# A change to a kernel

A Trainium2 kernel in Tile. Each change is traced through the code before it is run; then its result is given, and at the end why.

## The inputs

From the reference program:

~~~python
D_MODEL = 2048
BATCH = 1
SEQ = 512
DEPTH = 1
DEC_BATCH = 1
DEC_SEQ = 64
PAST_LEN = 512
CHUNK = 64
N_HEADS = 8
HEAD_DIM = 128
ATTN_W = N_HEADS * HEAD_DIM
CONV_GROUPS = 8
CONV_CH = D_MODEL - ATTN_W
CONV_WIDTH = 3
IN_COLS = 3 * ATTN_W + 3 * CONV_CH
D_FF = ((8 * D_MODEL + 3 * 256 - 1) // (3 * 256)) * 256
QBLOCK = 128
EPS = 1e-6
kernel_name = "stick_breaking_shortconv_hybrid_stream_step"
_drawn_inputs = setup_inputs
def setup_inputs(seed: int = 0) -> dict:
    key = jax.random.key(seed)
    ks = jax.random.split(key, 20)
    f32 = jnp.float32
    nrm = lambda k, shape, s: jax.random.normal(k, shape, f32) * s
    return {
        "x_prompt": nrm(ks[0], (BATCH, SEQ, D_MODEL), 1.0),
        "x_sample": nrm(ks[1], (DEC_BATCH, DEC_SEQ, D_MODEL), 1.0),
        "cache_k": nrm(ks[2], (DEPTH, DEC_BATCH, PAST_LEN, N_HEADS, HEAD_DIM), 1.0),
        "cache_v": nrm(ks[3], (DEPTH, DEC_BATCH, PAST_LEN, N_HEADS, HEAD_DIM), 1.0),
        "state_conv": nrm(ks[4], (DEPTH, DEC_BATCH, CONV_WIDTH - 1, CONV_CH), 1.0),
        "g_norm1": 1.0 + nrm(ks[5], (DEPTH, D_MODEL), 0.01),
        "w_in": nrm(ks[6], (DEPTH, D_MODEL, IN_COLS), D_MODEL ** -0.5),
        "g_q": 1.0 + nrm(ks[7], (DEPTH, HEAD_DIM), 0.01),
        "g_k": 1.0 + nrm(ks[8], (DEPTH, HEAD_DIM), 0.01),
        "conv_w": nrm(ks[9], (DEPTH, CONV_WIDTH, CONV_CH), CONV_WIDTH ** -0.5),
        "g_attn_out": 1.0 + nrm(ks[10], (DEPTH, ATTN_W), 0.01),
        "g_conv_out": 1.0 + nrm(ks[11], (DEPTH, CONV_CH), 0.01),
        "w_out": nrm(ks[12], (DEPTH, D_MODEL, D_MODEL), D_MODEL ** -0.5),
        "g_norm2": 1.0 + nrm(ks[13], (DEPTH, D_MODEL), 0.01),
        "w_gate": nrm(ks[14], (DEPTH, D_MODEL, D_FF), D_MODEL ** -0.5),
        "w_up": nrm(ks[15], (DEPTH, D_MODEL, D_FF), D_MODEL ** -0.5),
        "w_down": nrm(ks[16], (DEPTH, D_FF, D_MODEL), D_FF ** -0.5),
    }
def setup_inputs(seed=0):
    import zlib
    import numpy as np
    out = dict(_drawn_inputs(seed))
    spreads = {}
    factors = {'g_norm1': 3.739,
     'g_q': 8.0,
     'g_k': 5.404,
     'g_attn_out': 47.129,
     'g_conv_out': 43.536,
     'g_norm2': 31.593,
     'state_conv': 3.977}
    for name, (base, spread) in spreads.items():
        noise = np.random.default_rng([zlib.crc32(name.encode()), seed]).standard_normal(out[name].shape)
        drawn = base * np.exp(spread * noise) if base else spread * noise
        out[name] = __import__('jax').numpy.asarray(drawn.astype(out[name].dtype))
    for name, factor in factors.items():
        out[name] = (out[name] * factor).astype(out[name].dtype)
    return out
~~~

## The kernel

This version passes the check below. Parts that the changes do not touch are left out, as marked.

~~~python
import heapq
import math
from contextlib import ExitStack
import concourse.bass as bass
import concourse.tile as tile
from concourse import mybir
from concourse.masks import make_identity
from concourse._compat import with_exitstack
F32 = mybir.dt.float32
F32R = mybir.dt.float32r
AF = mybir.ActivationFunctionType
ALU = mybir.AluOpType
PSUM = bass.MemoryType.PSUM
P = 128
TP = 512
TS = 64
T = TP + TS
HALF = T // 2
# ... lines 19 to 23 left out
NG = 8
# ... lines 25 to 31 left out
NP = KD // 2
NFP = NFF // 2
DC = D // 256
# ... lines 35 to 44 left out
def down_calls():
    done, calls, gone = [0] * DC, [], 0
    for d, a, b in DOWN:
        assert done[d] == a and b <= gone + SLOTS
        done[d] = b
        calls.append([p + SLOTS for p in range(gone, min(done)) if p + SLOTS < NFP])
        gone = min(done)
    assert gone == NFP
# ... lines 53 to 80 left out
):
# ... lines 82 to 92 left out
    rpool = ctx.enter_context(tc.tile_pool(name="rpool", bufs=1, side="left"))
    tmp = ctx.enter_context(tc.tile_pool(name="tmp", bufs=2, side="left"))
# ... lines 95 to 98 left out
    acon = tc.alloc_tile_pool(name="acon", bufs=1, side="left")
# ... lines 100 to 121 left out
    UNITS = [(kind, fp, 0, NP) for fp in range(1, NFP) for kind in ("gate", "up")]
# ... lines 123 to 129 left out
        src, nk, ncol = specs[i]
# ... lines 131 to 138 left out
    def weight_parts(raw, hi, lo, a, b, lo_eng):
        nc.scalar.copy(out=hi[:, a:b], in_=raw[:, a:b])
        lo_eng.tensor_tensor(out=lo[:, a:b], in0=raw[:, a:b], in1=hi[:, a:b].bitcast(F32), op=ALU.subtract)
# ... lines 142 to 175 left out
    def split(hi, lo, src, lo_eng=None):
        nc.scalar.copy(out=hi, in_=src)
        (lo_eng or nc.vector).tensor_tensor(out=lo, in0=src, in1=hi.bitcast(F32), op=ALU.subtract)
    def parts(name):
        t = tmp.tile([P, 2, HALF], F32R, tag="hl", name=name)
# ... lines 181 to 201 left out
    nc.vector.tensor_scalar(out=mneg, in0=m01, scalar1=-NEG, scalar2=NEG, op0=ALU.mult, op1=ALU.add)
# ... lines 203 to 207 left out
    nc.vector.tensor_scalar(out=sneg, in0=s01, scalar1=-NEG, scalar2=NEG, op0=ALU.mult, op1=ALU.add)
    ps_z = tc.alloc_tile_pool(name="ps_z", bufs=1, space=PSUM)
    def misc(name):
        return ps_z.tile([P, 512], F32, tag="misc", name=name, bufs=2)
# ... lines 212 to 224 left out
    def turn_vectors():
        ps = misc("ps_vec")
# ... lines 227 to 239 left out
    apool = tc.alloc_tile_pool(name="apool", bufs=1, side="left")
# ... lines 241 to 246 left out
    R1 = rpool.tile([P, T], F32, tag="R", name="R1", bufs=2)
    XCH = ((0, 1), (1, 2), (2, 4), (4, 6), (6, 8), (8, 12), (12, 16))
    SCH = ((0, 4), (4, 8), (8, 16))
    ssx = rpool.tile([P, 5, len(XCH)], F32, name="ssx")
# ... lines 251 to 262 left out
    def turn_samples(c):
        k0, k1 = SCH[c]
        pss = misc(f"psx_s{c}")
# ... lines 266 to 268 left out
    def turn_x(kt, c, k, sc, pss):
        psx = ps_z.tile([P, 512], F32, tag=f"z{kt % 3}", name=f"psx{kt}")
# ... lines 271 to 274 left out
        elif kt < KD - 1:
            st = hpool.tile([P, T], F32, tag="st", name=f"st{kt}", bufs=7)
        else:
            st = rpool.tile([P, T], F32, tag="R", name=f"st{kt}", bufs=2)
# ... lines 279 to 282 left out
        st = st.rearrange("p (i t) -> p i t", i=2)
# ... lines 284 to 288 left out
        nc.vector.scalar_tensor_tensor(out=lo, in0=st, scalar=g1c[:, kt : kt + 1], in1=hi.bitcast(F32),
                                       op0=ALU.mult, op1=ALU.subtract)
    squares = [(c, i) for c in range(len(XCH)) for i in range(4)] + [(c, 4) for c in range(len(SCH))]
    def square(c, i):
        src = xin[c][:, i, :] if i < 4 else xsn[c]
# ... lines 294 to 302 left out
    with tc.manual_schedule(engines={mybir.EngineType.Activation, mybir.EngineType.DVE, mybir.EngineType.SP}):
        raw, raw3, src = weight_raw(0)
# ... lines 305 to 327 left out
        for kt in range(KD + LAG):
# ... lines 329 to 338 left out
            if kt == 0:
                psg = misc("ps_g1")
# ... lines 341 to 349 left out
            if kt == 16:
                nc.vector.tensor_tensor(out=lo1[:, :1024], in0=raws[1][:, :1024], in1=hi1[:, :1024].bitcast(F32),
                                        op=ALU.subtract)
                weight_parts(raws[1], hi1, lo1, 1024, 2048, nc.vector)
            if kt >= 4 and not (kt >= 9 and kt % 2) and kt != 14 and squares and XCH[squares[0][0]][1] <= kt:
                square(*squares.pop(0))
# ... lines 356 to 359 left out
        while squares:
            square(*squares.pop(0))
        nc.sync.dma_start(out=xt_dram[KD - 1], in_=stores[0][1])
        turn_vectors()
        ssr = rpool.tile([P, 5], F32, name="ssr")
        nc.vector.reduce_sum(out=ssr, in_=ssx, axis=mybir.AxisListType.X)
        nc.vector.tensor_scalar(out=ssr, in0=ssr, scalar1=1.0 / D, scalar2=EPS, op0=ALU.mult, op1=ALU.add)
        rst = rpool.tile([P, 5], F32, name="rst")
        nc.gpsimd.tensor_tensor(out=rst, in0=ssr, in1=nhalf, op=ALU.pow)
    def row_scale():
        psr = misc("ps_r1")
        psr2 = misc("ps_r1s")
# ... lines 372 to 378 left out
    def rsqrt_mean(dst, src, n, width, ms=None, t=None):
        if ms is None:
            ms = tmp.tile([P, HALF], F32, tag="ms", name="ms", bufs=1)[:, :width]
            t = tmp.tile([P, HALF], F32, tag="t", name="t", bufs=1)[:, :width]
        y = tmp.tile([P, HALF], F32, tag="y", name="y")[:, :width]
        nc.vector.tensor_scalar(out=ms, in0=src, scalar1=1.0 / n, scalar2=EPS, op0=ALU.mult, op1=ALU.add)
# ... lines 385 to 388 left out
        nc.vector.scalar_tensor_tensor(out=dst, in0=t, scalar=1.5, in1=y, op0=ALU.add, op1=ALU.mult)
    def channel_sums(src_hi, src_lo, a, b, name):
        ps = misc(name)[:, : b - a]
# ... lines 392 to 407 left out
    def project(evac, banks=(None, None), defer=None, then=None):
# ... lines 409 to 411 left out
        for bank, (a, b) in zip(banks, HALVES):
            if bank:
                ps = ps_z.tile([P, 512], F32, tag=bank, name="pjz")[:, :HALF]
# ... lines 415 to 421 left out
    def add_squares(acc, src, first):
        if first:
            nc.scalar.activation(out=acc, in_=src, func=AF.Square)
        else:
            sq = tmp.tile([P, HALF], F32, tag="sq", name="sqm")
            nc.scalar.activation(out=sq, in_=src, func=AF.Square)
            nc.gpsimd.tensor_tensor(out=acc, in0=acc, in1=sq, op=ALU.add)
    turns = {}
    def put_mix(g, i, src, gcol, acc, first):
        turns["mx"] = turns.get("mx", 0) + 1
        if "mx" in bt and turns["mx"] % 3 == 0:
            t = bt["mx"]
        else:
            t = tmp.tile([P, 2, HALF], F32R, tag="hl", name="mx")
        nc.scalar.activation(out=t[:, 0], in_=src, func=AF.Copy, scale=gcol)
        add_squares(acc, src, first)
        nc.vector.scalar_tensor_tensor(out=t[:, 1], in0=src, scalar=gcol, in1=t[:, 0].bitcast(F32),
                                       op0=ALU.mult, op1=ALU.subtract)
        nc.gpsimd.dma_start(out=mix_dram[i, g].rearrange("f p t -> p f t"), in_=t.bitcast(F32))
    def head_forms():
# ... lines 442 to 449 left out
        for k in range(NH // 2):
# ... lines 451 to 457 left out
            def put(f, src, lo_eng):
                t = bt["stage"][:, turn[0] % NP]
# ... lines 460 to 465 left out
            for f, out, a, b in ((5, b11, b12, b11), (7, b12, b12, b22), (6, b22, b22, b11), (4, b21, b21, b22)):
                nc.gpsimd.tensor_tensor(out=out, in0=a, in1=b, op=ALU.subtract)
# ... lines 468 to 470 left out
            if k == 1:
                bt["raw"] = apool.tile([P, 2048], F32, tag="oa", name="raw_c")
# ... lines 473 to 475 left out
    def group_scale(acc, dst, rows_of):
        four = cpool.tile([P, 2, 2, HALF], F32R, tag="uc", name="sqg")
        for i, (a, b) in enumerate(HALVES):
# ... lines 479 to 482 left out
            ms, t = (tmp.tile([P, HALF], F32, tag=tag, name=tag + "g") for tag in ("r", "sq"))
            rsqrt_mean(dst[:, a:b], ss, 8 * P, HALF, ms, t)
            yield rows_of
    acc_a = rpool.tile([P, T], F32, tag="R", name="acc_a", bufs=2)
    def x_sums():
# ... lines 488 to 490 left out
        stt, tt = nc.vector.scalar_tensor_tensor, nc.vector.tensor_tensor
# ... lines 492 to 495 left out
        for j in range(NP):
# ... lines 497 to 502 left out
            stt(out=b11, in0=b12, scalar=ge, in1=b11, op0=ALU.mult, op1=ALU.subtract)
            yield 8
            stt(out=b12, in0=b12, scalar=ge, in1=b22, op0=ALU.mult, op1=ALU.subtract)
# ... lines 506 to 508 left out
            tt(out=b22, in0=b22, in1=b11, op=ALU.subtract)
            yield 8
            stt(out=b21, in0=b21, scalar=go, in1=b22, op0=ALU.mult, op1=ALU.subtract)
# ... lines 512 to 517 left out
    def norm_evac(name, gcol, dst_f, dst_hi, dst_lo, first, after=None):
        E = t1.tile([P, T], F32, tag="E", name=f"E{name}", bufs=2)
        def rest(a, b, sh, sl):
# ... lines 521 to 524 left out
            r = tmp.tile([P, HALF], F32, tag="r", name="r")
# ... lines 526 to 532 left out
        def evac(ps, a, b):
            nc.vector.tensor_tensor(out=E[:, a:b], in0=ps, in1=R1[:, a:b], op=ALU.mult)
            sq = tmp.tile([P, HALF], F32, tag="sq", name="sq")
# ... lines 536 to 540 left out
    def to_tokens(src, name, dst):
        pa = misc(f"{name}a")
# ... lines 543 to 546 left out
        pb = misc(f"{name}b")
        nc.tensor.transpose(pb[:, :P], src[:, T - P : T], ident)
        nc.scalar.copy(out=dst[:, 4, :], in_=pb[:, :P])
    def softplus(dst, ps, scratch):
# ... lines 551 to 553 left out
        nc.vector.scalar_tensor_tensor(out=dst, in0=ps, scalar=0.0, in1=scratch, op0=ALU.max, op1=ALU.add)
    kw = dict(start=False, skip_group_check=True)
    def attend(h, st):
        yield 15 + (9 if h == 0 else 0)
        qf, qh, ql, kf, kh, kl, kcT, cV = (st[n] for n in ("qf", "qh", "ql", "kf", "kh", "kl", "kcT", "cV"))
        z = [ps_z.tile([P, 512], F32, tag=f"z{i}", name=f"z{i}") for i in range(3)]
# ... lines 560 to 573 left out
        for b in (2, 1, 0):
# ... lines 575 to 582 left out
            if b == 2:
                nc.gpsimd.tensor_tensor(out=pb[2][:, P:], in0=pb[2][:, P:], in1=pb[3], op=ALU.add)
# ... lines 585 to 587 left out
            if b == 1:
                nc.gpsimd.tensor_tensor(out=pb[1][:, P:], in0=pb[1][:, P:], in1=pb[2], op=ALU.add)
# ... lines 590 to 592 left out
        zs = misc("zs")
# ... lines 594 to 603 left out
        def weights(b):
            for i in ((2, 3) if b == 2 else (b,)):
                nc.vector.scalar_tensor_tensor(out=zb[i][:, :P], in0=zb[i][:, :P], scalar=0.0, in1=mneg,
                                               op0=ALU.min, op1=ALU.add)
# ... lines 608 to 629 left out
        po = misc("po")
# ... lines 631 to 643 left out
        for b in (2, 1, 0):
            nc.gpsimd.tensor_tensor(out=sums[:, b * TS : (b + 1) * TS], in0=sums[:, (b + 1) * TS : (b + 2) * TS],
                                    in1=sp[:, (b + 1) * TS : (b + 2) * TS], op=ALU.add)
        split(sh, sl, sp)
        yield 18
        cz = misc("cz")
# ... lines 650 to 655 left out
        nc.vector.tensor_tensor(out=ws[:, TS:], in0=cz[:, :320], in1=zc, op=ALU.add)
        nc.vector.scalar_tensor_tensor(out=ws[:, 320:], in0=ws[:, 320:], scalar=0.0, in1=sneg,
                                       op0=ALU.min, op1=ALU.add)
        nc.scalar.activation(out=ws[:, TS:], in_=ws[:, TS:], func=AF.Exp)
        yield 16
        os_ = misc("os")
# ... lines 662 to 668 left out
    def values(h, st, Ev):
# ... lines 670 to 677 left out
        st.update(vtok=vtok, vh=vh, vl=vl)
    def keys_cached(st, lag):
        yield lag
        kc = misc("kc")
# ... lines 682 to 686 left out
        st = {}
# ... lines 688 to 718 left out
    head_mode.close()
    cstate = rpool.tile([P, 2, 2, NG], F32, name="cstate")
    bt = {}
    def open_b():
        pipe.flush()
        t1.release()
        bt["pool"] = bpool = tc.alloc_tile_pool(name="bpool", bufs=1, reuse_waits="tile", side="left")
        bt["stage"] = bpool.tile([P, NP, 2, HALF], F32R, tag="t3", name="hf")
        for q in (1, 2):
            load_sum(q)
        bt["acc"] = acon.tile([P, T], F32, tag="ac", name="acc_c")
        pipe.spawn(head_forms(), 2)
    def load_sum(q):
        t = bt[q] = bt["pool"].tile([P, NP, 2, HALF], F32R, tag=f"t{q}", name=f"xs_t{q}")
        nc.sync.dma_start(out=t.bitcast(F32), in_=xs_dram[q].rearrange("j f p t -> p j f t"))
    def open_units():
        cx = apool.tile([P, 1024 + UW + 2 * HALF], F32, tag="ob", name="cx")
        bt["mx"] = cx[:, 1024 + UW :].rearrange("p (f t) -> p f t", t=HALF).bitcast(F32R)
        bt["s1"] = cx[:, :1024].rearrange("p (j c) -> p j c", c=P)
        bt["c"] = cx[:, 1024 : 1024 + UW - 2]
    uc = cpool.tile([P, UC], F32, tag="uc", name="uc")
    u = uc[:, :UW]
    def taps(g):
        return bt["c"] if g % 2 and g >= STD else uc[:, UW + 4 : 2 * UW + 2]
    def begin_u(g):
        nc.gpsimd.memset(u[:, 0:2], 0.0)
        for r in range(2):
            nc.gpsimd.tensor_copy(u[:, TP + 2 + r : TP + 3 + r], col("st", r * NG + g))
    def put_u(a, b, x, y):
        e = min(b, TP)
        nc.vector.tensor_tensor(out=u[:, a + 2 : e + 2], in0=x[:, : e - a], in1=y[:, : e - a], op=ALU.mult)
        if b > TP:
            nc.vector.tensor_tensor(out=u[:, TP + 4 :], in0=x[:, e - a :], in1=y[:, e - a :], op=ALU.mult)
    def end_u(g):
        nc.gpsimd.tensor_copy(cstate[:, 0, :, g], u[:, TP : TP + 2])
        nc.gpsimd.tensor_copy(cstate[:, 1, :, g], u[:, UW - 2 : UW])
        c = taps(g)
        nc.scalar.activation(out=c, in_=u[:, 0 : UW - 2], func=AF.Copy, scale=col("cw", g))
        for r in (1, 2):
            nc.vector.scalar_tensor_tensor(out=c, in0=u[:, r : UW - 2 + r], scalar=col("cw", r * NG + g), in1=c,
                                           op0=ALU.mult, op1=ALU.add)
    def put_o(g, i, t):
        a, b = HALVES[i]
        c, e = taps(g), min(b, TP)
        nc.vector.tensor_tensor(out=t[:, : e - a], in0=t[:, : e - a], in1=c[:, a:e], op=ALU.mult)
        if b > TP:
            nc.vector.tensor_tensor(out=t[:, e - a :], in0=t[:, e - a :], in1=c[:, TP + 2 :], op=ALU.mult)
        put_mix(g, i, t, col("gc", g), bt["acc"][:, a:b], g == 0)
    def conv_group(g):
        gates = []
        def evac_gc(ps, a, b):
            t = tmp.tile([P, HALF], F32, tag="sq", name="gcr")
            nc.vector.tensor_tensor(out=t, in0=ps, in1=R1[:, a:b], op=ALU.mult)
            nc.vector.tensor_tensor(out=t, in0=t, in1=R1[:, a:b], op=ALU.mult)
            gates.append(t)
        project(evac_gc)
        begin_u(g)
        project(lambda ps, a, b: put_u(a, b, ps, gates[a // HALF]),
                then=(lambda: call_columns(range(2))) if g == STD - 1 else None)
        def evac_gb(ps, a, b):
            if not bt:
                open_b()
            if a == 0:
                end_u(g)
            t = tmp.tile([P, HALF], F32, tag="y", name="gbr")
            nc.vector.tensor_tensor(out=t, in0=ps, in1=R1[:, a:b], op=ALU.mult)
            put_o(g, a // HALF, t)
        if g == STD - 1:
            for p_ in (1, 2):
                conv_prepare(0, p_)
        project(evac_gb)
    CU = [x for g in range(STD, NG, 2) for x in (("u", g), ("u", g + 1), ("b", g))]
    NCU = len(CU)
    CU += [("o", d) for d in range(DC)]
    cstart = [3 * AW + CW, 3 * AW + 2 * CW, 3 * AW, 3 * AW + P]
    cfree, cregion, cst, coper = [], {}, {}, {}
    cwanted = [(n, c) for n in range(NCU) for c in range(2)] + [(n, None) for n in range(NCU, len(CU))]
    cturn = [0]
    def call_columns(gone):
        cfree.extend(gone)
        while cwanted:
            n, c = cwanted[0]
            place = [q for q in cfree if c is not None or q < 2][:1]
            if not place:
                return
            cwanted.pop(0)
            q = place[0]
            cfree.remove(q)
            raw = bt["raw"] if q == 2 else raw_tile["A"][:, q, :]
            if c is None:
                d = CU[n][1]
                nc.sync.dma_start(out=raw.rearrange("p (k c) -> p k c", c=2 * P),
                                  in_=w_out[:AW, 2 * d * P : 2 * (d + 1) * P].rearrange("(k p) c -> p k c", p=P))
                v = raw.rearrange("p (j s h c) -> p j s h c", s=2, h=2, c=P)
                for c in range(2):
                    cregion[n, c] = q, v[:, :, 0, c, :], v[:, :, 1, c, :]
            else:
                c0 = cstart[c + 2 * (CU[n][0] == "b")] + CU[n][1] * P
                nc.sync.dma_start(out=raw.rearrange("p (k c) -> p k c", c=P),
                                  in_=w_in[:, c0 : c0 + P].rearrange("(k p) c -> p k c", p=P))
                v = raw.rearrange("p (j s c) -> p j s c", s=2, c=P)
# ... lines 820 to 848 stand in the diff
                call_columns([q])
    ft = {}
    def conv_frames(n, p_, j):
        if n >= NCU:
            t = ft[p_][:, j]
            return t[:, 0, :], t[:, 1, :]
        if p_ in (5, 6, 7, 4):
            q = {5: 0, 6: 1, 7: 2, 4: 3}[p_]
            t = bt[q][:, j] if q else xt[j][:, 0, 1]
            return t[:, 0, :], t[:, 1, :]
        return x_two(2 * j + (p_ > 1), int(p_ == 3))
    def conv_multiply(ps, n, p_, start):
        whl, m = coper.pop((n, p_)), NP if n < NCU else NH // 2
        for j in range(m):
            xh, xl = conv_frames(n, p_, j)
            for q, (w_, x_) in enumerate(((0, xh), (1, xh), (0, xl))):
                mm(ps, whl[:, w_, j, :], x_, start=(start and j == 0 and q == 0), stop=(j == m - 1 and q == 2),
                   skip_group_check=True)
            pipe.tick()
    def conv_run(n, p_):
        st, (kind, g) = cst[n], CU[n]
        def kept(tag):
            t = tmp.tile([P, HALF], F32, tag=tag, name="part", bufs=None if tag == "r" else 1)
            nc.scalar.copy(out=t, in_=st["y"])
            return t
        def done(c, i, ps, part=None):
            a, b = HALVES[i]
            tag = {(0, 0): "sq", (1, 1): "y"}.get((c, i), "r") if kind == "u" else "y"
            if kind == "o":
                x = x2(2 * g + c)[:, a:b]
                if part is None:
                    nc.scalar.copy(out=x, in_=ps)
                else:
                    nc.vector.tensor_tensor(out=x, in0=ps, in1=part, op=ALU.add)
                return
            t = st[c, i] = tmp.tile([P, HALF], F32, tag=tag, name="cv")
            if part is not None:
                nc.vector.tensor_tensor(out=t, in0=ps, in1=part, op=ALU.add)
                ps = t
            nc.vector.tensor_tensor(out=t, in0=ps, in1=R1[:, a:b], op=ALU.mult)
            if kind == "b":
                put_o(g + c, i, t)
            elif (1 - c, i) in st:
                if i:
                    begin_u(g)
                put_u(a, b, st[0, i], st[1, i])
        if p_ == 1:
            st["y"] = ps_pj.tile([P, HALF], F32, tag="pj", name="psy")
# ... lines 897 to 908 stand in the diff
        elif p_ == 5:
            conv_multiply(st["y"], n, 5, False)
            done(1, 1, st["w"], kept("acc"))
        elif p_ == 3:
            conv_multiply(st["y"], n, 3, False)
            done(0, 1, st["y"])
        else:
            conv_multiply(st["w"], n, 4, False)
            done(1, 0, st["w"], st["u2"])
            if kind == "u":
                end_u(g)
        st["left"] -= 1
        if not st["left"]:
            del cst[n]
    def load_forms(tile_, at, f):
        ft[f] = tile_[:, at : at + NH // 2]
        nc.sync.dma_start(out=ft[f].bitcast(F32), in_=form_dram[f - 1].rearrange("j f p t -> p j f t"))
    def open_out():
        xpool.release()
        bt["y"] = ypool = tc.alloc_tile_pool(name="ypool", bufs=1, reuse_waits="tile", side="right")
        x2t.extend(ypool.tile([P, 2, T], F32, tag=f"y{j}", name=f"x2_{j}") for j in range(NP))
        bt["m"] = tc.alloc_tile_pool(name="mpool", bufs=1, reuse_waits="tile", side="right")
        bt["mc"] = bt["m"].tile([P, 2, NG, 2, HALF], F32R, name="mixc")
        bt["R"] = rpool.tile([P, T], F32, tag="R", name="R_c", bufs=2)
        pipe.spawn(load_rest())
        pipe.spawn(state_out())
        pipe.spawn(group_scale(bt["acc"], bt["R"], 7), 7 * 28)
    def load_rest():
        for i in range(2):
            yield 80
            nc.sync.dma_start(out=bt["mc"][:, i].bitcast(F32), in_=mix_dram[i].rearrange("k f p t -> p k f t"))
    def add_x(d):
        nc.gpsimd.dma_start(out=x2t[d], in_=xt_dram[2 * d : 2 * d + 2].rearrange("k p t -> p k t"), accum_op=ALU.add)
    def state_out():
        yield 6
        pst = misc("ps_state")
        nc.tensor.transpose(pst[:32, :P], cstate.rearrange("p a r g -> p (a r g)"), ident)
        cst = rpool.tile([32, P], F32, name="cst")
        nc.scalar.copy(out=cst, in_=pst[:32, :P])
        nc.sync.dma_start(out=conv_prompt[0, 0].rearrange("r (g c) -> (r g) c", c=P), in_=cst[:16, :])
        nc.sync.dma_start(out=conv_sample[0, 0].rearrange("r (g c) -> (r g) c", c=P), in_=cst[16:, :])
    x2t = []
    def x2(kt):
        return x2t[kt // 2][:, kt % 2, :]
    for g in range(STD):
        conv_group(g)
    for j in range(NP):
        nc.sync.dma_start(out=xt[j][:, 0, 1].bitcast(F32), in_=xs_dram[0, j].rearrange("f p t -> p f t"))
    pipe.flush()
    open_units()
    corder = [(0, 1), (0, 2), (1, 1), (1, 2), (0, 7), (0, 6), (0, 5), (0, 3), (0, 4), (1, 6), (1, 7), (1, 5)]
    for n in range(2, len(CU)):
# ... lines 961 to 986 stand in the diff
            for at, f in enumerate({1: (1, 2), 2: (6, 7), 3: (5, 3)}[q]):
                load_forms(t, 4 * at, f)
            if p_ == 7:
                load_forms(apool.tile([P, NH // 2, 2, HALF], F32R, tag="oa", name="forms0"), 0, 4)
        if (n, p_) == (NCU - 1, 3):
            open_out()
        if n >= NCU and p_ == 4:
            add_x(n - NCU)
        if k_ in (len(corder) - 10, len(corder) - 5):
            load_weight()
        if k_ == len(corder) - 4:
            split_weight(nc.vector)
    turn_mode.close()
    ypool, mpool, mc, R_c = (bt[n] for n in ("y", "m", "mc", "R"))
    def out_proj(two, R, after=None):
        for c in range(D // 256):
            whi, wlo = next_weight()
            for j in range(2):
                kt = 2 * c + j
                for i, (a, b) in enumerate(HALVES):
                    ps = ps_pj.tile([P, HALF], F32, tag="pj", name="pjo")
                    product(ps, whi, wlo, slice(j * P, (j + 1) * P), two, 8, i)
                    t = tmp.tile([P, HALF], F32, tag="r", name="po")
                    nc.vector.tensor_tensor(out=t, in0=ps, in1=R[:, a:b], op=ALU.mult)
                    nc.vector.tensor_tensor(out=x2(kt)[:, a:b], in0=t, in1=x2(kt)[:, a:b], op=ALU.add)
                if after:
                    after(kt)
    pipe.flush()
    bt["pool"].release()
    cpool.release()
    apool.release()
    acon.release()
    h2pool = tc.alloc_tile_pool(name="h2pool", bufs=1, reuse_waits="tile", side="left")
    SB = 2 * FORMS
    h2s = [h2pool.tile([P, n * SB, HALF], F32R, tag=f"s{n}", name=f"h2_s{n}") for n in (2, 1)]
    h2z = h2pool.tile([P, 3 * KD - 3 * SB, HALF], F32R, tag="z", name="h2_z")
    places = [h2s[0][:, q, :] for q in range(2 * SB)] + [h2z[:, q, :] for q in range(6)]
    places += [h2s[1][:, q, :] for q in range(SB)]
    h2a = [(places[2 * k], places[2 * k + 1]) for k in range(KD)]
    b22s = [(places[2 * k], places[2 * k + 1]) for k in range(KD, KD + NP)]
# ... lines 1027 to 1033 stand in the diff
        return b22s[kt // 2] if kt % 2 else (b12h[:, kt // 2, :], b12l[:, kt // 2, :])
    def after_b2(kt):
        for i, (a, b) in enumerate(HALVES):
            hi, lo = h2(kt, i)
            src = x2(kt)[:, a:b]
            nc.scalar.activation(out=hi, in_=src, func=AF.Copy, scale=col("g2", kt))
            nc.vector.scalar_tensor_tensor(out=lo, in0=src, scalar=col("g2", kt), in1=hi.bitcast(F32),
                                           op0=ALU.mult, op1=ALU.subtract)
            if kt == 0:
                nc.scalar.activation(out=acc2[i], in_=src, func=AF.Square)
            else:
                sq = tmp.tile([P, HALF], F32, tag="sq", name="sq2")
                nc.scalar.activation(out=sq, in_=src, func=AF.Square)
                nc.gpsimd.tensor_tensor(out=acc2[i], in0=acc2[i], in1=sq, op=ALU.add)
        if kt % 4 == 3:
            m = kt // 4
            for k in (4 * m, 4 * m + 2):
                nc.sync.dma_start(out=x2_dram[k : k + 2].rearrange("k p t -> p k t"), in_=x2t[k // 2])
    out_proj(lambda k, i: (mc[:, i, k, 0, :], mc[:, i, k, 1, :]), R_c, after_b2)
    R2 = rpool.tile([P, T], F32, tag="R", name="R2", bufs=2)
    parts2 = []
    for i in range(2):
        sh, sl = parts("sq2")
        split(sh, sl, acc2[i])
        parts2.append((sh, sl))
    def row_scale2():
        for i, (a, b) in enumerate(HALVES):
            ss = channel_sums(*parts2[i], a, b, "ss2")
            rsqrt_mean(R2[:, a:b], ss, D, HALF)
    mpool.release()
    tpool = tc.alloc_tile_pool(name="tpool", bufs=1, reuse_waits="tile", side="right")
    t12 = tpool.tile([P, 2, NP - 1, 2, HALF], F32R, name="t12")
    t12z = tpool.tile([P, 2, 2, HALF], F32R, tag="t12z", name="t12z")
    t34 = []
    def frame_sum(p_, j, f):
        q = {5: 0, 6: 1, 7: 0, 4: 1}[p_]
        return t34[j][:, q, f, :] if p_ in (7, 4) else t12[:, q, j, f, :] if j < NP - 1 else t12z[:, q, f, :]
    turn = [0]
    def ps_tile(name):
        turn[0] += 1
        if turn[0] % 2:
            return ps_pj.tile([P, HALF], F32, tag="pj", name=name)
        return ps_z.tile([P, 512], F32, tag=f"z{turn[0] // 2 % 3}", name=name)[:, :HALF]
    def frame_sums():
        for j in range(NP):
            ev, od = x2(2 * j), x2(2 * j + 1)
            ge, go = col("g2", 2 * j), col("g2", 2 * j + 1)
            b11 = tmp.tile([P, HALF], F32, tag="ms", name="b11", bufs=1)
            b22 = tmp.tile([P, HALF], F32, tag="t", name="b22", bufs=1)
            nc.scalar.activation(out=b11, in_=ev[:, :HALF], func=AF.Copy, scale=ge)
            nc.scalar.activation(out=b22, in_=od[:, HALF:], func=AF.Copy, scale=go)
            ta = b12pool.tile([P, 2, HALF], F32, tag="ta", name="ta")
            tb = b12pool.tile([P, 2, HALF], F32, tag="tb", name="tb")
            t1, t2, t3, t4 = ta[:, 0], ta[:, 1], tb[:, 0], tb[:, 1]
            nc.vector.scalar_tensor_tensor(out=t1, in0=ev[:, HALF:], scalar=ge, in1=b11, op0=ALU.mult, op1=ALU.subtract)
            nc.vector.tensor_tensor(out=t2, in0=b22, in1=t1, op=ALU.subtract)
            nc.vector.scalar_tensor_tensor(out=t3, in0=ev[:, HALF:], scalar=ge, in1=b22, op0=ALU.mult, op1=ALU.subtract)
            nc.vector.scalar_tensor_tensor(out=t4, in0=od[:, :HALF], scalar=go, in1=t2, op0=ALU.mult, op1=ALU.subtract)
            two = t12[:, :, j] if j < NP - 1 else t12z
            split(two[:, :, 0, :], two[:, :, 1, :], ta)
            t34.append(ypool.tile([P, 2, 2, HALF], F32R, tag=f"y{j}", name=f"t34_{j}"))
            split(t34[j][:, :, 0, :], t34[j][:, :, 1, :], tb)
            yield 9
# ... lines 1097 to 1105 stand in the diff
        q = nc.gpsimd if fp == NFP - 1 else nc.sync
        q.dma_start(out=hid_dram[fp][2 * n - 2 : 2 * n].rearrange("f p t -> p f t"), in_=t.bitcast(F32))
    def put_forms(fp, c, i):
        h = hid[fp]
        def both(a, b, out, op=ALU.subtract):
            nc.vector.tensor_tensor(out=out, in0=a, in1=b, op=op)
        def last_forms():
            yield 12
            h["t1"] = h[0, 0]
            both(h[0, 1], h[0, 0], h["t1"])
            put_form(fp, 5, h["t1"])
            yield 6
            both(h[0, 1], h[1, 1], h[0, 1])
            put_form(fp, 7, h[0, 1])
            yield 6
            both(h[1, 1], h["t1"], h[1, 1])
            put_form(fp, 6, h[1, 1])
            yield 6
            put_form(fp, 2, h[1, 0])
            yield 6
            both(h[1, 0], h[1, 1], h[1, 0])
            put_form(fp, 4, h[1, 0])
            del hid[fp]
        if fp == NFP - 1 and (c, i) in ((0, 1), (1, 0)):
            if i:
                pipe.spawn(last_forms())
            return
        if (c, i) != (0, 1):
            put_form(fp, {(0, 0): 1, (1, 0): 2, (1, 1): 3}[c, i], h[c, i])
        if "t1" not in h and (0, 0) in h and (0, 1) in h:
            h["t1"] = h[0, 0]
            both(h[0, 1], h[0, 0], h["t1"])
            put_form(fp, 5, h["t1"])
        if "t2" not in h and "t1" in h and (1, 1) in h:
            both(h[0, 1], h[1, 1], h[0, 1])
            put_form(fp, 7, h[0, 1])
            h["t2"] = h[1, 1]
            both(h[1, 1], h["t1"], h["t2"])
            put_form(fp, 6, h["t2"])
        if "t2" in h and (1, 0) in h:
            both(h[1, 0], h["t2"], h[1, 0])
            put_form(fp, 4, h[1, 0])
            del hid[fp]
    def finish(kind, fp, c, i, ps, part=None):
        a, b = HALVES[i]
        if kind == "gate":
            s = gates[c, i] = tmp.tile([P, HALF], F32, tag="r" if i else "y", name="gs")
        else:
            s = tmp.tile([P, HALF], F32, tag="sq", name="ut") if c == i else h2pool.tile([P, HALF], F32, tag="hx", name="ux", bufs=2)
        if part is None:
            nc.vector.tensor_tensor(out=s, in0=ps, in1=R2[:, a:b], op=ALU.mult)
        else:
            nc.vector.tensor_tensor(out=s, in0=ps, in1=part, op=ALU.add)
            nc.vector.tensor_tensor(out=s, in0=s, in1=R2[:, a:b], op=ALU.mult)
        if kind == "gate":
            nc.scalar.activation(out=s, in_=s, func=AF.Silu)
            return
        nc.vector.tensor_tensor(out=s, in0=s, in1=gates.pop((c, i)), op=ALU.mult)
        hid.setdefault(fp, {})[c, i] = s
        put_forms(fp, c, i)
    def wide(kind, hold=None):
        pss = {}
        for kk in range(2):
            whi, wlo = next_weight()
            for i, j in ((1, 0), (1, 1), (0, 0), (0, 1)):
                if kk == 0:
                    pss[j, i] = ps_tile("pw")
                for k in range(8):
                    xh, xl = h2(8 * kk + k, i)
                    for n, (w_, x_) in enumerate(((whi, xh), (wlo, xh), (whi, xl))):
                        mm(pss[j, i], w_[:, k, j * P : (j + 1) * P], x_,
                           start=(kk == 0 and k == 0 and n == 0), stop=(kk == 1 and k == 7 and n == 2))
                    pipe.tick()
                if kk == 1:
                    finish(kind, 0, j, i, pss[j, i])
            if hold and kk == 0:
                hold()
    region = {}
    free = []
    wanted = [(0, 0), (1, 0), (0, 1), (1, 1)] + [(n, c) for n in range(2, NGU) for c in range(2)]
# ... lines 1186 to 1195 left out
    def load_columns(gone=(), one=False):
        free.extend(gone)
        while wanted and room(*wanted[0]) and (one or not hold):
            n, c = wanted.pop(0)
# ... lines 1200 to 1222 left out
    b12pool.release()
    w2pool = tc.alloc_tile_pool(name="w2pool", bufs=1, reuse_waits="tile", side="left")
# ... lines 1225 to 1253 left out
    def weight_sums(n):
        st, m, tt = unit[n], UNITS[n][3], nc.vector.tensor_tensor
        st["a21"], st["a22"] = (region[n, 1][0][:, :, q, :] for q in range(2))
        st["s1"] = w2pool.tile([P, NP, P], F32, tag="s1", name="s1")[:, :m]
        tt(out=st["s1"], in0=st["a21"], in1=st["a22"], op=ALU.add)
        yield
        tt(out=st["a21"], in0=st["a21"], in1=st["a11"], op=ALU.subtract)
        yield
        tt(out=st["a11"], in0=st["s1"], in1=st["a11"], op=ALU.subtract)
        yield 6
        tt(out=st["a12"], in0=st["a12"], in1=st["a11"], op=ALU.subtract)
        yield 3
    summing = []
    def prepare(n, p_):
        st = unit.setdefault(n, {"summed": -1})
        m = UNITS[n][3]
        if p_ == 1:
            st["a11"], st["a12"] = (region[n, 0][0][:, :, q, :] for q in range(2))
# ... lines 1272 to 1277 left out
        src = {1: "a11", 2: "a12", 3: "a12", 4: "a22", 5: "s1", 6: "a11", 7: "a21"}[p_]
# ... lines 1279 to 1282 left out
        if n >= NGU:
            if p_ == 1:
                summing.append(n)
            if summing and p_ != 2:
# ... lines 1287 to 1289 left out
                if unit[k]["summed"] == 3:
                    summing.pop(0)
        if p_ in (3, 4):
            st["gone"] = st.get("gone", 0) + 1
            if n < NGU:
                load_columns(region.pop((n, p_ - 3))[1])
            elif st["gone"] == 2:
                load_columns(region.pop((n, 0))[1])
    def one_sum(n):
        st = unit[n]
# ... lines 1300 to 1302 left out
    def multiply(ps, n, p_, start):
        whl, xs_ = operand.pop((n, p_)), frames(n, p_)
# ... lines 1305 to 1309 left out
    def run(n, p_):
        st = unit[n]
        kind, fp = UNITS[n][:2]
        def kept(tag):
            t = tmp.tile([P, HALF], F32, tag=tag, name="part", bufs=1)
            nc.scalar.copy(out=t, in_=st["y"])
            return t
        def done(c, i, ps, part=None):
            if kind != "down":
                finish(kind, fp, c, i, ps, part)
            elif n in last:
                store_y(n, c, i)
        def add(c, i, ps, part=None):
            if kind != "down":
                return
            if n in first:
                if part is not None:
                    nc.vector.tensor_tensor(out=acc[fp, c, i], in0=ps, in1=part, op=ALU.add)
                else:
                    nc.scalar.copy(out=acc[fp, c, i], in_=ps)
                return
            if ps is not None:
                nc.vector.tensor_tensor(out=acc[fp, c, i], in0=ps, in1=acc[fp, c, i], op=ALU.add)
            if part is not None:
                nc.gpsimd.tensor_tensor(out=acc[fp, c, i], in0=acc[fp, c, i], in1=part, op=ALU.add)
        if kind == "down" and p_ == 1 and n in first:
            take_blocks(fp)
        later = n not in first
        if p_ == 1:
            st["y"] = ps_pj.tile([P, HALF], F32, tag="pj", name="psy")
            multiply(st["y"], n, 1, True)
            st["p1"] = kept("ms")
        elif p_ == 2:
            x = ps_z.tile([P, 512], F32, tag="z0", name="psx2")[:, :HALF]
            multiply(x, n, 2, True)
            add(0, 0, x, st["p1"])
            done(0, 0, x, st["p1"])
        elif p_ == 6:
            multiply(st["y"], n, 6, False)
            st["u2"] = kept("ms" if n == NGU - 1 else "t")
            if later:
                add(1, 0, None, st["u2"])
        elif p_ == 7:
            st["w"] = ps_z.tile([P, 512], F32, tag=f"z{n % 2 + 1}", name="psw")[:, :HALF]
            multiply(st["w"], n, 7, True)
            if later:
                add(1, 1, st["w"])
        elif p_ == 5:
            multiply(st["y"], n, 5, False)
            u4 = kept("acc")
            add(1, 1, None if later else st["w"], u4)
            done(1, 1, st["w"], u4)
        elif p_ == 3:
            multiply(st["y"], n, 3, False)
            add(0, 1, st["y"])
            done(0, 1, st["y"])
        else:
            multiply(st["w"], n, 4, False)
            add(1, 0, st["w"], None if later else st["u2"])
            done(1, 0, st["w"], st["u2"])
# ... lines 1370 to 1378 left out
    def take_blocks(d):
# ... lines 1380 to 1384 left out
        elif d < 3:
            t = down["t"] if d == 1 else ypool.tile([P, 4, HALF], F32, tag=f"y{NP - 1}", name=f"acc{d}")
            two = [t[:, 0:2, :], t[:, 2:4, :]]
        elif d < 6:
            four = [pool.tile([P, HALF], F32, tag=tag, name=f"acc{d}", bufs=2)
                    for pool, tag in (((tmp, "y"), (tmp, "r")) if d == 4 else ((tmp, "sq"), (h2pool, "hx")))
# ... lines 1391 to 1394 left out
        else:
            pool, tag = (tmp, "hl") if d == 6 else (rpool, "R")
# ... lines 1397 to 1410 left out
    def add_residual(d):
        for c in range(2):
            for i, (a, b) in enumerate(HALVES):
                nc.gpsimd.dma_start(out=acc[d, c, i], in_=x2_dram[2 * d + c][:, a:b], accum_op=ALU.add)
# ... lines 1415 to 1428 left out
    def store_y(n, c, i):
        d = UNITS[n][1]
        src, cs, f0 = acc[d, c, i], slice((2 * d + c) * P, (2 * d + c + 1) * P), HALVES[i][0]
# ... lines 1432 to 1444 left out
        elif (d, c) in one:
            rest = both[d, c].rearrange("p i t -> p (i t)")[:, 2 * P : 2 * P + 2 * r], 2 * P
        one[d, c] = i
        def work():
            yield 4 if quick else 9
            po = misc("pot")[:, : 3 * P]
# ... lines 1451 to 1476 left out
    for k_ in range(AHEAD):
        prepare(*order[k_])
    for k_, (n, p_) in enumerate(order):
# ... lines 1480 to 1485 left out
        if k_ + AHEAD < len(order):
            prepare(*order[k_ + AHEAD])
# ... lines 1488 to 1497 left out
        if n >= NGU:
            pairs += calls[n - NGU] if p_ == 4 else ()
            since += UNITS[n][3]
            if pairs and since >= PACE:
                load_pair(pairs.pop(0))
# ... lines 1503 to 1508 left out
    mode.close()
# ... lines 1510 to 1513 left out
    ps_z.release()
# ... lines 1515 to 1539 left out
~~~

## The check

Each version is built for the chip and then run in the instruction-level simulator with its race detector on. The run must end, and the outputs must be finite and agree with the reference within bounds. A version can fail by a data race, a semaphore race, a deadlock, NaN or inf, wrong values, a read of memory that it has not written, or a refusal by the build. The simulator fills memory that was never written with NaN and refuses most reads of bytes that still belong to an earlier tile. Tile gives a tile its slot at its first write; tiles of one tag take their slots in the order in which the code first writes them, while other ready work may be reordered; a deadlock over slots is found when the kernel is built.

## Change 1, to the kernel above

~~~diff
--- before.py
+++ after.py
@@ -820,29 +820,39 @@
                 cregion[n, c] = q, v[:, :, 0, :], v[:, :, 1, :]
     def conv_prepare(n, p_):
         st, tt, m = cst.setdefault(n, {"left": 7, "gone": []}), nc.vector.tensor_tensor, NP if n < NCU else NH // 2
-        gone = st["gone"]
-        first_sum = p_ in (6, 7) and 6 not in gone and 7 not in gone
+        gone, early = st["gone"], n < NCU
+        first_sum = early and p_ in (6, 7) and 6 not in gone and 7 not in gone
         if p_ == 1:
             _, st["a11"], st["a12"] = cregion[n, 0]
-        if first_sum:
+            st["at"] = {p: st[s] for p, s in ((1, "a11"), (2, "a12"))}
+        at = st["at"]
+        if first_sum or not early and p_ == 6:
             _, st["a21"], st["a22"] = cregion[n, 1]
-            st["s2"] = bt["s1"][:, :m]
-            tt(out=st["a21"], in0=st["a21"], in1=st["a11"], op=ALU.subtract)
-            if p_ == 6:
-                tt(out=st["s2"], in0=st["a21"], in1=st["a22"], op=ALU.add)
-        src = st[{1: "a11", 2: "a12", 3: "s2", 4: "a22", 5: "a21", 6: "s2", 7: "a21"}[p_]]
+            a11, a12, a21, a22 = (st[s] for s in ("a11", "a12", "a21", "a22"))
+            own = bt["s1"] if early else bt["s1"][:, n % 2 * m : (n % 2 + 1) * m]
+            at.update({3: own, 4: a22, 5: a21, 6: own, 7: a21} if early else {3: a12, 4: a22, 5: own, 6: a11, 7: a21})
+            if not early:
+                tt(out=own, in0=a21, in1=a22, op=ALU.add)
+            tt(out=a21, in0=a21, in1=a11, op=ALU.subtract)
+            if not early:
+                tt(out=a11, in0=own, in1=a11, op=ALU.subtract)
+            elif p_ == 6:
+                tt(out=own, in0=a21, in1=a22, op=ALU.add)
+        if not early and p_ == 3:
+            tt(out=at[3], in0=at[3], in1=at[6], op=ALU.subtract)
+        src = at[p_]
         cturn[0] += 1
         whl = wpool.tile([P, 2, NP, P], F32R, tag=("whi", "wlo")[cturn[0] % 2], name="whl")[:, :, :m]
         coper[n, p_] = whl
         nc.scalar.copy(out=whl[:, 0], in_=src)
         if first_sum and p_ == 7:
-            tt(out=st["s2"], in0=st["a21"], in1=st["a22"], op=ALU.add)
+            tt(out=at[6], in0=at[7], in1=at[4], op=ALU.add)
         tt(out=whl[:, 1], in0=src, in1=whl[:, 0].bitcast(F32), op=ALU.subtract)
         gone.append(p_)
-        if p_ in (6, 7) and not first_sum:
-            tt(out=st["a21"], in0=st["s2"], in1=st["a11"], op=ALU.add)
-            tt(out=st["s2"], in0=st["a12"], in1=st["s2"], op=ALU.subtract)
-        if p_ == 4 or p_ in (2, 6, 7) and all(q in gone for q in (2, 6, 7)):
+        if early and p_ in (6, 7) and not first_sum:
+            tt(out=at[5], in0=at[6], in1=st["a11"], op=ALU.add)
+            tt(out=at[3], in0=st["a12"], in1=at[6], op=ALU.subtract)
+        if p_ == 4 or (p_ in (2, 6, 7) and all(q in gone for q in (2, 6, 7)) if early else p_ == 3):
             c = int(p_ == 4)
             q = cregion.pop((n, c))[0]
             if n < NCU or (n, 1 - c) not in cregion:
@@ -897,12 +907,12 @@
             conv_multiply(st["y"], n, 1, True)
             st["p1"] = kept("r" if n == NCU else "ms")
         elif p_ == 2:
-            x = ps_z.tile([P, 512], F32, tag="z0", name="psx2")[:, :HALF]
+            x = (misc("psx3") if n == NCU else ps_z.tile([P, 512], F32, tag="z0", name="psx2"))[:, :HALF]
             conv_multiply(x, n, 2, True)
             done(0, 0, x, st["p1"])
         elif p_ == 6:
             conv_multiply(st["y"], n, 6, False)
-            st["u2"] = kept("t")
+            st["u2"] = kept("r" if n == NCU + 1 else "t")
         elif p_ == 7:
             st["w"] = ps_z.tile([P, 512], F32, tag=f"z{n % 2 + 1}", name="psw")[:, :HALF]
             conv_multiply(st["w"], n, 7, True)
@@ -961,26 +971,28 @@
         if n == NCU - 1:
             corder += [(n, 1), (n - 1, 3), (n - 1, 4), (n, 6), (n, 7), (n, 5), (n, 2), (n, 4), (n, 3)]
         elif n == NCU:
-            corder += [(n, 1), (n, 2), (n + 1, 1), (n + 1, 2), (n, 6), (n, 7), (n, 5), (n, 3), (n, 4)]
-            corder += [(n + 1, 6), (n + 1, 7), (n + 1, 5)]
+            corder += [(n + q, p_) for a in ((1, 2), (6, 7)) for q in range(2) for p_ in a]
+            corder += [(n, 5), (n + 1, 5), (n, 4), (n, 3), (n + 1, 4), (n + 1, 3)]
         elif n == NCU + 1:
             pass
+        elif n == NCU + 2:
+            corder += [(n, p_) for p_ in (1, 2, 6, 7, 5)]
         else:
             corder += [(n, 1), (n - 1, 3), (n - 1, 4), (n, 2), (n, 6), (n, 7), (n, 5)]
     corder += [(len(CU) - 1, 3), (len(CU) - 1, 4)]
     start_mode = ExitStack()
     start_mode.enter_context(tc.manual_schedule(engines={mybir.EngineType.Activation, mybir.EngineType.DVE}))
     conv_prepare(1, 1)
-    begin = [(), (3, 4), (5,), (6, 7), (8,), (), (9,), (10,), (11, 12)]
+    begin = [(), (3, 4), (5,), (6, 7), (8,), (), (9,), (10, 11), (12,)]
     turn_mode = ExitStack()
     for k_, (n, p_) in enumerate(corder):
         if (n, p_) == (NCU - 1, 1):
             turn_mode.enter_context(tc.manual_schedule(engines={mybir.EngineType.SP}))
+        if k_ == len(begin) - 1:
+            start_mode.close()
         conv_run(n, p_)
         for q in begin[k_] if k_ < len(begin) else range(k_ + 4, min(k_ + 5, len(corder))):
             conv_prepare(*corder[q])
-        if k_ == len(begin) - 1:
-            start_mode.close()
         if n == NCU - 1 and p_ in (6, 7, 4):
             q = {6: 1, 7: 2, 4: 3}[p_]
             t = bt["pool"].tile([P, NH, 2, HALF], F32R, tag=f"t{q}", name=f"forms{q}")
@@ -1027,7 +1039,8 @@
     b12pool = tc.alloc_tile_pool(name="b12pool", bufs=1, reuse_waits="tile", side="left")
     b12h = b12pool.tile([P, NP, HALF], F32R, name="b12h")
     b12l = b12pool.tile([P, NP, HALF], F32R, name="b12l")
-    acc2 = [b12pool.tile([P, HALF], F32, name=f"acc2_{i}") for i in range(2)]
+    acc2t = b12pool.tile([P, 2, HALF], F32, tag="acc2", name="acc2")
+    acc2 = [acc2t[:, i, :] for i in range(2)]
     def h2(kt, i):
         if i == 0:
             return h2a[kt]
@@ -1097,9 +1110,15 @@
     gates = {}
     hid = {}
     spare = []
+    stage0 = [lambda: tmp.tile([P, 2, HALF], F32R, tag="hl", name="form"),
+              lambda: rpool.tile([P, 2, HALF], F32R, tag="R", name="form_R", bufs=2),
+              lambda: tmp.tile([P, 2, HALF], F32R, tag="hl", name="form"),
+              lambda: b12pool.tile([P, 2, HALF], F32R, tag="acc2", name="form_b")]
     def put_form(fp, n, src):
         if fp == NFP - 1 and n > 3:
             t = spare.pop(0)()
+        elif fp == 0 and stage0:
+            t = stage0.pop(0)()
         else:
             t = tmp.tile([P, 2, HALF], F32R, tag="hl", name="form")
         split(t[:, 0], t[:, 1], src)
~~~

### Trace

1. Hunks in order.
 - `conv_prepare`: for `n >= NCU` the operand sums change to a second schedule. `bt["s1"]` is split in halves by `n % 2`, a map `st["at"]` is added, and region release moves to p_ 4 and p_ 3.
 - `conv_run`: for `n == NCU` product 2 goes to `misc("psx3")`. `u2` of `NCU + 1` goes to tmp tag "r".
 - `corder`: the first two "o" units interleave and end `(n, 5), (n + 1, 5), (n, 4), (n, 3), (n + 1, 4), (n + 1, 3)`. `NCU + 2` gets five products.
 - `begin` changes, and `start_mode.close()` moves before the run of index 8.
 - `acc2` becomes one `[P, 2, HALF]` tile of tag "acc2".
 - `stage0` gives the first four forms of fp 0 slots in "hl", "R", "hl" and "acc2".

2. Are the new sums right? For an "o" unit at p_ 6: own = a21+a22 (S1), a21 = a21-a11, a11 = S1-a11 (S2). At p_ 3: a12 = a12-S2. `weight_sums` in the passing code forms the same four, and its `src` map {3: a12, 5: s1, 6: a11, 7: a21} matches the new `at`. The early branch gives a21-a11, then own = a21+a22, later S1 = own+a11 and own = a12-own, as before. The values agree. All operands are SBUF fp32 on DVE, starting at partition 0.

3. Are operands overwritten too early? a11 is rewritten in prepare 6, and prepare 1 has already copied it to `whl`. a12 is rewritten in prepare 3, after prepare 2. At[6] is a11 and is still S2 then. For `NCU`, both orders hold: 1, 2, 6, 7, 5, 4, 3. The halves of `s1` are `[0:4]` and `[4:8]` of 8 blocks, with m = `NH // 2` = 4. `NCU + 2` rewrites the half of `NCU` in its prepare 6, after prepare (NCU, 5). The last early unit's full `s1` is last read at (NCU-1, 3), which precedes (NCU, 6). Nothing is clobbered.

4. Region release: the expression parses as `p_ == 4 or (... if early else p_ == 3)`. For `NCU`, prepare 4 pops (n, 1); `(n, 0)` is still in `cregion`, so nothing is freed. Prepare 3 pops (n, 0) and calls `call_columns([q])`. `NCU + 2` can then load, and its prepare 1 comes three entries later. For units from `NCU + 2` on 3 comes before 4 and the second pop frees. The loads never precede the last read of the raw region in program order.

5. Temporary slots in the interleave. p1 of `NCU` is in "r" and ends at (NCU, 2). p1 of `NCU + 1` is in "ms". u2 of `NCU` is in "t" (bufs=1) until (NCU, 4). u2 of `NCU + 1` would need a second "t" before that, and the diff gives it "r" instead. "acc" is consumed inside each p_ 5. Could `group_scale`, which also takes "r", collide? It is spawned with 7 * 28 = 196 ticks; "o" products tick 4 times each, so it starts around product 49 of 56, long after (NCU + 1, 4). `w` uses z{n%2+1}, distinct for the two units, and "psy" has two live tiles, as in the old order. No slot cycle shows here.

6. `psx3`: `misc` has bufs=2. `state_out` takes one at tick 7, about the time `psx3` is being written; that makes two. DVE evacuates `psx3` right after product 2. The bank is whole (512 fp32), so accumulation flags cannot cross.

7. `done` and what follows it for kind "o". `x = x2(2 * g + c)[:, a:b]`. The four quarters of `x2t[d]` are written as: p_ 2 → (0, 0), p_ 5 → (1, 1), p_ 4 → (1, 0), p_ 3 → (0, 1) by `nc.scalar.copy(out=x, in_=ps)`. After the run, the unchanged line `if n >= NCU and p_ == 4: add_x(n - NCU)` issues `nc.gpsimd.dma_start(out=x2t[d], ..., accum_op=ALU.add)` over the whole `[P, 2, T]` tile. Does p_ 4 still come last?
 - Old order: `(n, 3), (n, 4)` for NCU, and `(n - 1, 3), (n - 1, 4)` for the others. All four quarters were written before the add.
 - New order for d = 0: (NCU, 2), (NCU, 5), (NCU, 4), then `add_x(0)`, and only then (NCU, 3). At the add, `x2t[0][:, 0, HALF:T]` (columns 288 to 575) has no writer.
 - d = 1: (NCU + 1, 4), `add_x(1)`, then (NCU + 1, 3): the same.
 - d = 2 (middle): (NCU+3, 1), (NCU+2, 3), (NCU+2, 4), add: correct. d = 7 (last): 3 then 4: correct.

8. What that access does. The Trainium skill's DMA page says that an accumulating DMA reads its destination and writes it later, so the add reads that quarter. `x2t[0]` comes from `ypool`, allocated after `xpool.release()`, and took its slot at the first write in (NCU, 2). That write covers the (0, 0) quarter only. The (0, 1) quarter is either never written or still an earlier tile's bytes. The dependency tracker cannot help: it orders the later copy after the DMA, since that is program order. Even without the refusal, the copy at p_ 3 would overwrite the quarter with the bare product, dropping the residual x for channel tile 0 (and 2) in the second half, which gives wrong values. No printed line adds x a second time: `add_x` has this one call.

9. Remaining places.
 - `begin`: indices 0, 1, 2 are prepared beforehand, then 3 to 12 by k_ = 8. k_ = 9 prepares 13, so none is skipped, and at most four wait after k_ = 7 (8 to 11), the steady lead.
 - `acc2t`: `[P, 2, HALF]` fp32 is as many bytes as two `[P, HALF]` tiles. `form_b` reuses it after `parts2` has read `acc2`; b12pool is released only later.
 - `form_R`: 2 * 288 = 576 columns, the size of "R". R_c's last read is in `out_proj`, so its slot frees while R2 stays.

10. Weighing. The finding in step 7 is certain on every schedule, since the order is the program's own. It is met at the first "o" unit. The accumulate's read of an unfilled quarter comes before any output can be compared; a wrong residual is the fallback if that read were not refused. The forecast is a read of memory that the new tile has not written.

Verdict before the run: it reads memory that it has not written, or goes out of bounds (chance of passing: 3 in 100).

### Result

The version read memory that it had not written, or went out of bounds.

~~~text
RuntimeError: Attempt to read data for sbuf tensor x2_0_8269 (id: 776) accessed memory that's potentially conflicting with
  - x_4_128 (line 236, id: 20)
~~~

## Trying a fix

Step 7 found it: `x2_0_8269` (id 776) is `x2t[0]`, read by `add_x(0)` after (NCU, 4) while its (0, 1) quarter still holds bytes of `x_4_128` (id 20, line 236). `add_x` must follow the unit's last product; keying it to that keeps the new `corder`, and mends d = 1 too.

~~~diff
--- before.py
+++ after.py
@@ -1003,5 +1003,5 @@
         if (n, p_) == (NCU - 1, 3):
             open_out()
-        if n >= NCU and p_ == 4:
+        if n >= NCU and n not in cst:
             add_x(n - NCU)
         if k_ in (len(corder) - 10, len(corder) - 5):
~~~

`conv_run` deletes `cst[n]` only when `left` reaches 0, and every prepare of a unit precedes its last run, so each `add_x` is issued once, with all four quarters written. No slot or tile is added. The build already found no deadlock. What remains is a fault in the later `stage0` slots or in values, which the early stop could have hidden; steps 2 to 6 and 9 speak against one. Chance of passing: 88 in 100.

The patched version passed the check.

The run confirms the cure: the adds for d = 0 and 1 now follow their last products, and the changed `corder` stays whole. For units from `NCU + 2` on, the add falls after product 4 as before, so no order is added there and nothing is given up. The `cst` that `state_out` binds is local and does not disturb the test. The other hunks passed together, none tested alone. The patched version was not run on a chip.

## Why change 1 failed

The unchanged condition `p_ == 4` took product 4 to be a unit's last. The passing kernel was protected by its order: `(n, 3), (n, 4)` for `NCU`, `(n - 1, 3), (n - 1, 4)` for the others.

The rule that decides comes from the Trainium skill's DMA page: an accumulating DMA reads its destination and writes it later, so the whole destination must be filled first.

The values would be wrong on a chip too (not run).

The trace in hindsight. The forecast was right. Step 7 decided it, by setting the unchanged `p_ == 4` condition against the new order of both interleaved units; step 8 added that the accumulate reads. HALF is 288, so the missing quarter is columns 288 to 575, as step 7 gives it.

The message settles step 8's alternative: the bytes belonged to an earlier tile. Step 5's timing of `group_scale` rests on the left-out body of `pipe`, and its two live "psy" tiles on the left-out allocation of `ps_pj`; the patched version keeps those lines and passed. The trace named no second fault, and the run showed none.

To carry over. When a change reorders the products that fill a tile, look for unchanged conditions that use a product's number to mean "the last one". Test each such condition for every unit, most of all before an accumulating DMA, which reads its destination.
